# A change to a kernel

A Trainium2 kernel in raw Bass. Each change is traced through the code before it is run; then its result is given, and at the end why.

## The inputs

From the reference program:

~~~python
D_MODEL = 1024
BATCH = 1
SEQ = 256
DEPTH = 1
GRID_W = 64
CTX_LEN = 256
NORM_EPS = 1e-6
ROPE_BASE = 10000.0
MASK_VALUE = -1e30
DA_HEADS = 4
DA_HEAD_DIM = 64
Q_BLOCK = 128
WA_HEADS = 8
WA_KV_HEADS = 2
WA_GROUP = WA_HEADS // WA_KV_HEADS
WA_HEAD_DIM = 64
WINDOW = 128
BAND_BLOCK = WINDOW
QA_COLS = DA_HEADS * 2 * DA_HEAD_DIM
KA_COLS = DA_HEADS * 2 * DA_HEAD_DIM
VA_COLS = DA_HEADS * 2 * DA_HEAD_DIM
QB_COLS = WA_HEADS * WA_HEAD_DIM
KB_COLS = WA_KV_HEADS * WA_HEAD_DIM
VB_COLS = WA_KV_HEADS * WA_HEAD_DIM
IN_COLS = QA_COLS + KA_COLS + VA_COLS + QB_COLS + KB_COLS + VB_COLS
SPLIT_POINTS = [QA_COLS, QA_COLS + KA_COLS, QA_COLS + KA_COLS + VA_COLS,
                QA_COLS + KA_COLS + VA_COLS + QB_COLS,
                QA_COLS + KA_COLS + VA_COLS + QB_COLS + KB_COLS]
DA_OUT = DA_HEADS * 2 * DA_HEAD_DIM
WA_OUT = WA_HEADS * WA_HEAD_DIM
MIX_WIDTH = DA_OUT + WA_OUT
N_EXPERTS = 32
TOP_K = 4
D_EXPERT = 1024
SWIGLU_LIMIT = 7.0
MOBA_HEADS = 8
def setup_inputs(seed=0):
    out = dict(first_inputs(seed))
    for name, value in second_inputs(seed + 1).items():
        if name != "x":
            out[name + "_2"] = value
    return out
def setup_inputs(seed=0):
    import zlib
    import numpy as np
    out = dict(_drawn_inputs(seed))
    spreads = {}
    factors = {'norm1_g': 2.961,
     'lam_k1': 8.0,
     'lam_q2': 8.0,
     'sink': 64.0,
     'b_router': 3.815,
     'b_gate_up': 8.0,
     'b_down': 22.104,
     'norm_mem_2': 3.091,
     'ffn_conv_b_2': 3.446,
     'subln_g': 3.0,
     'swa_sinks_2': 4.478}
    for name, (base, spread) in spreads.items():
        noise = np.random.default_rng([zlib.crc32(name.encode()), seed]).standard_normal(out[name].shape)
        drawn = base * np.exp(spread * noise) if base else spread * noise
        out[name] = __import__('jax').numpy.asarray(drawn.astype(out[name].dtype))
    for name, factor in factors.items():
        out[name] = (out[name] * factor).astype(out[name].dtype)
    return out
~~~

## The kernel

This version passes the check below. Parts that the changes do not touch are left out, as marked.

~~~python
from contextlib import ExitStack
import numpy as np
import concourse.bass as bass
from concourse import mybir
F32 = mybir.dt.float32
F32R = mybir.dt.float32r
I32 = mybir.dt.int32
U32 = mybir.dt.uint32
ALU = mybir.AluOpType
ACT = mybir.ActivationFunctionType
AX = mybir.AxisListType
P = 128
D = 1024
KC = D // P
T = 256
TT = T // P
# ... lines 17 to 20 left out
MEM_SCALE = P ** -0.5
MASKED = -1e30
LAM_INIT = 0.2
N_EXPERTS = 32
TOP_K = 4
SLOTS = 64
ROUNDS_MORE = T // SLOTS - 1
D_EXPERT = 1024
FFN = 2816
FC = FFN // P
SWIGLU_LIMIT = 7.0
SWIGLU_ALPHA = 1.702
NUM_BUCKETS = 32
RING = 6
# ... lines 35 to 45 stand in the diff
         ("conv_w", 132), ("conv_b", 44), ("cvec", 16), ("w_router", 256), ("lam", 256), ("sink", 8),
         ("swa_sink", 8), ("b_router", 32)]
SMALL_AT = {}
SMALL_N = 0
for _name, _width in SMALL:
    SMALL_AT[_name] = (SMALL_N, _width)
    SMALL_N += _width
AT_X = 0
AT_HX = 2048
AT_YT = 6144
# ... lines 56 to 61 left out
AT_XG, AT_SGT, AT_S, AT_SG, AT_SEL = 6144, 7168, 7424, 7680, 7936
AT_KME, AT_VME, AT_BIAS, AT_BGU, AT_BDN = 4096, 5120, 10240, 13312, 15360
AT_G, AT_LIN, AT_SIGM, AT_U, AT_A, AT_AT, AT_Y = 16384, 16896, 17408, 17920, 18432, 18944, 19456
# ... lines 65 to 69 left out
AT_GMB, AT_GSW, AT_GME = 8192, 22272, 4096
# ... lines 71 to 100 left out
def build(nc, io, out):
    ctx = ExitStack()
    with ctx:
# ... lines 104 to 107 left out
        with nc.sbuf_tensor("ring", [P, RING, SLOT], F32) as ring:
            pass
        with nc.sbuf_tensor("ring_r", [P, RING, SLOT], F32R) as ring_r:
# ... lines 111 to 114 left out
        with nc.sbuf_tensor("arena", [P, ARENA], F32) as arena:
            pass
        with nc.sbuf_tensor("arena_r", [P, ARENA], F32R) as arena_r:
# ... lines 118 to 153 left out
        ps = ctx.enter_context(nc.psum_tensor("ps", [P, 8, 512], F32))
        bias_rows = nc.dram_tensor("bias_rows", [16, 512], F32)
        def col(name):
            at, width = SMALL_AT[name]
# ... lines 158 to 168 left out
        def slot(index, a):
            return ring[:, index, :].rearrange("p (a n) -> p a n", a=a)
        ident = col("ident")
# ... lines 172 to 190 left out
        xg, sgt, s_hot = buf(AT_XG, KC, 2 * SLOTS), buf(AT_SGT, T), buf(AT_S, TT, 2, SLOTS)
        sg_hot, esel = buf(AT_SG, TT, 2 * SLOTS), buf(AT_SEL, SLOTS)
        memT, bias = buf(AT_MEM, KC, T), buf(AT_BIAS, 8, 384)
        b_gu, b_dn = buf(AT_BGU, 2 * D_EXPERT), buf(AT_BDN, D)
        g_e, lin_e, sig_e, u_e, a_e = (buf(x, 512) for x in (AT_G, AT_LIN, AT_SIGM, AT_U, AT_A))
        aT_e, y_e = buf(AT_AT, 4, P), buf(AT_Y, 512)
# ... lines 197 to 205 left out
        gate = [buf(AT_GMB, KC, T), buf(AT_GSW, KC, T), buf(AT_GME, KC, T)]
# ... lines 207 to 216 left out
        slot_full = [sem(f"slot_full{i}") for i in range(RING)]
        ada_mm, moe_units, more_units = sem("ada_mm"), sem("moe_units"), sem("more_units")
# ... lines 219 to 256 left out
        class MoeSems:
            def __init__(self, pre):
                self.gather_mm, self.x_ready = sem(pre + "gather_mm"), sem(pre + "x_ready")
                self.s_ready, self.sel_ready = sem(pre + "s_ready"), sem(pre + "sel_ready")
                self.sg_ready, self.h_free = sem(pre + "sg_ready"), sem(pre + "h_free")
                self.g_ready, self.sig_ready = sem(pre + "g_ready"), sem(pre + "sig_ready")
                self.u_ready, self.a_ready = sem(pre + "u_ready"), sem(pre + "a_ready")
                self.at_mm, self.at_ready = sem(pre + "at_mm"), sem(pre + "at_ready")
                self.sgt_mm, self.sgt_ready = sem(pre + "sgt_mm"), sem(pre + "sgt_ready")
                self.y_ready, self.round_done = sem(pre + "y_ready"), sem(pre + "round_done")
# ... lines 267 to 274 stand in the diff
                out_.append(io[stream][at:at + P * n_].rearrange("(p n) -> p n", p=P))
                at += P * n_
            return out_
        w_gu, w_dn = io["w_gate_up"], io["w_down"]
        first, second = units("first", FIRST), units("second", SECOND)
        def unit_dst(index, src):
            return ring[:, index, 0:src.shape[1]]
        def filled(u):
# ... lines 283 to 293 stand in the diff
        COPIED = [i for i, (n, _) in enumerate(JOBS) if n[0] in "kv"]
        EARLY = 10
        MEM_JOB = 4
        BIAS_JOB = 2
        COL_BANKS = (6, 4, 3, 2)
        ROW_BANKS = (5, 7)
        PARTS1 = [(U_IN + u, 512, m) for u in range(4) for m in range(4)] + [(U_IN + 4, 2 * P, m) for m in range(2)]
        N_PARTS1 = len(PARTS1)
        JOB_PARTS = ([(0, 1), (2, 3)] + [(4 + i,) for i in range(4)] + [(8 + i // 2 * 2, 9 + i // 2 * 2) for i in range(4)]
                     + [(12, 13), (14, 15), (16,), (17,), ()])
# ... lines 304 to 354 left out
        def part_of(n, of):
            c, width, i = PARTS[n]
            v = of[:, SLOT_C[c % RING2], :]
            if width is None:
# ... lines 359 to 376 left out
        freed = [(ada_mm, n + 1) for n in range(4)]
        freed += [(proj_mm, 1 + max(LAST_JOB[p] for p in range(N_PARTS1) if PARTS1[p][0] == U_IN + u)) for u in range(5)]
        freed += [(kv_mm, 1), (kv_mm, 3)]
        freed += [(ada_mm, n + 1) for n in range(4, 12)] + [(out_mm, 2), (out_mm, 4), (kv_mm, 4)]
        freed_c = [(br_mm, 4 * (c - V_BR) + 4) if V_BR <= c < V_OUT
                   else (part_mm, 1 + max(n for n, part in enumerate(PARTS) if part[0] == c))
                   for c in range(len(second))]
        @block.sync
        def _(sp):
            def load(u, dst, src):
# ... lines 387 to 395 stand in the diff
                if u == U_IN + 4:
                    sp.dma_start(memT, io["memT"]).then_inc(mem_in, 16)
# ... lines 398 to 426 stand in the diff
            for k in range(KC):
                sp.wait_ge(o_set, k + 1)
                sp.dma_start(out[:, k, :], xT[:, k, :]).then_inc(o_out, 16)
            sp.wait_ge(o_out, 16 * KC)
        def bias_loads(engine, group, landed):
            for qt in range(TT):
                keys, at = P * (qt + 1), P * qt
                for quad in range(4):
                    q_last = P * qt + 32 * quad + 31
                    src = bass.AP(bias_rows, 512 * 8 * group + T - 1 - q_last, [[1, 32], [512, 8], [1, keys]])
                    engine.dma_start(bias[32 * quad:32 * quad + 32, :, at:at + keys], src).then_inc(landed, 16)
        BIAS_LOADS = 4 * TT
        @block.gpsimd
        def _(pool):
# ... lines 441 to 444 left out
            nc.gpsimd.memset(b_gu, 0.0).then_inc(bgu_zero, 1)
# ... lines 446 to 448 left out
        def _(pe):
            def mm(out_, lhsT, rhs, start, stop, **kw):
                return nc.tensor.matmul(out_, lhsT, rhs, start=start, stop=stop, **kw)
            def sum_squares(norm, src, bank, width, k0=0, k1=KC):
                for k in range(k0, k1):
                    pe.wait_ge(sq_set, KC * norm + k + 1)
                    mm(ps[:, bank, 0:width], ones[:], src[:, k % 2, :], k == 0, k == KC - 1).then_inc(sq_used, 1)
            pe.wait_ge(ones_set, 2)
            sum_squares(NORM1, sq, 7, 2 * T)
            def ada_rows(n, bank):
                u = n if n < 4 else U_MOD2 + n - 4
                w = slot(u % RING1, KC)
                pe.wait_ge(slot_full[u % RING1], filled(u))
# ... lines 462 to 468 left out
            def ada_turn(n, bank):
# ... lines 470 to 472 left out
                nc.tensor.transpose(ps[:, bank, 0:P], modrow[:, n % 2, :], ident).then_inc(ada_t, 1)
# ... lines 474 to 481 left out
            def project(n):
# ... lines 483 to 506 left out
                else:
                    wide = T if name[0] == "q" else 2 * T
# ... lines 509 to 584 left out
            def memory_job(n):
# ... lines 586 to 593 left out
                pe.wait_ge(slot_full[u % RING1], filled(u))
# ... lines 595 to 627 left out
            for n in range(4):
                u = U_OUT + n // 2
                w = slot(u % RING1, KC)
                pe.wait_ge(slot_full[u % RING1], filled(u))
# ... lines 632 to 658 left out
            for t in range(TT):
                mm(ps[:, 4, 32 * t:32 * t + 32], col("tri"), chosen[:, t, :], True, t == 0)
                if t:
                    mm(ps[:, 4, 32 * t:32 * t + 32], ones[:], chosen[:, 0, :], False, True)
            for t in range(TT):
                last = mm(ps[:, 4, 64:96], ones[:], chosen[:, t, :], t == 0, t == TT - 1)
            last.then_inc(rank_mm, 1)
            for t in range(TT):
                last = nc.tensor.transpose(ps[0:32, 5, P * t:P * t + P], gates[:, t, 0:N_EXPERTS], ident)
# ... lines 668 to 672 left out
            def start_sums(chunks):
                for m in chunks:
                    mm(ps[:, 4 + m // 2, T * (m % 2):T * (m % 2) + T], b_dn[0:N_EXPERTS, P * m:P * m + P], gates_t[:],
# ... lines 676 to 681 left out
            def round_pe(S, r, first):
                def gather(half):
                    for c in range(4):
                        for t in range(TT):
                            last = mm(ps[:, 2, P * c:P * c + P], hx2tm[:, t, P * (4 * half + c):P * (4 * half + c) + P],
                                      s_hot[:, t].rearrange("p a b -> p (a b)"), t == 0, t == TT - 1)
                    last.then_inc(S.gather_mm, 1)
                def combine():
                    for c in range(4):
                        for half in range(2):
                            m = 4 * half + c
                            rows_ = slice(SLOTS * half, SLOTS * half + SLOTS)
# ... lines 694 to 763 stand in the diff
            round_pe(MAIN, 0, start_sums)
            with if_more(pe):
                pe.sem_inc(more_units, 1)
                with pe.Fori(0, ROUNDS_MORE) as r:
                    round_pe(MORE, r, None)
            def columns(n, o, hi, lo):
                w_hi, w_lo = part_hi(n), part_of(n, ring_r)
                pe.wait_ge(w_lo_set, N_PARTS1 + n + 1)
                for k in range(KC):
                    if n == 0:
# ... lines 774 to 832 left out
            def turn_c(a):
# ... lines 834 to 838 left out
                for c in range(heads):
                    for kt in range(nk):
                        at = P * (nk * c + kt)
# ... lines 842 to 859 left out
            def branch(n):
# ... lines 861 to 865 left out
                pe.wait_ge(slot_full[SLOT_C[(V_BR + b) % RING2]], filled_c(V_BR + b))
# ... lines 867 to 908 left out
            def down(f, m):
                n = 2 * J_DN + f
                return split_product(ps[:, 4 + m // 2, T * (m % 2):T * (m % 2) + T], part_hi(n)[:, m, :],
                                     part_of(n, ring_r)[:, m, :], f_hi[:, f, :], f_lo[:, f, :], f == 0 and m % 2 == 0,
                                     f == FC - 1)
# ... lines 914 to 931 left out
        def _(act):
            A = nc.scalar.activation
            tables = [0]
            def load_table(func):
                at = tables[0]
# ... lines 937 to 968 left out
            def split_hi1(p):
                u = PARTS1[p][0]
                act.wait_ge(slot_full[u % RING1], filled(u))
                if p >= HI_PARTS:
                    act.wait_ge(proj_mm, LAST_JOB[p - HI_PARTS] + 1)
                A(part_hi(p), part1(p, ring), ACT.Copy).then_inc(w_hi_set, 1)
            split_hi1(0)
            for k in range(KC):
                act.wait_ge(hx_x, k + 1)
                A(hx_hi[:, k, 0:T], hx[:, k, 0:T], ACT.Copy).then_inc(h_hi_set, 1)
            for p in range(1, HI_PARTS):
                split_hi1(p)
            for k in range(KC):
                act.wait_ge(hx_c, k + 1)
                A(hx_hi[:, k, T:2 * T], hx[:, k, T:2 * T], ACT.Copy).then_inc(h_hi_set, 1)
# ... lines 984 to 1007 left out
            for n in range(EARLY):
                copy_job(n)
                if n == BIAS_JOB:
                    for g in range(2):
                        act.wait_ge(brow_mm, g + 1)
                        A(brow[0:8, g], ps[0:8, ROW_BANKS[g], :], ACT.Copy).then_inc(brow_set, 1)
# ... lines 1014 to 1025 left out
            def copy_turn(kind, s, c=0):
                act.wait_ge(pt_mm, turn(kind, s, c) + 1)
                src = ps[:, 2, :].rearrange("p (a b) -> p a b", a=4)
                if kind == "y":
                    A(yT[:, 0:4, P * s:P * s + P], src, ACT.Copy, scale=subln_s[:, 0:1]).then_inc(pt_set, 1)
                else:
                    if s >= 2:
                        act.wait_ge(pv_mm, s - 1)
                    A(pT_a[s % 2][:, c], src, ACT.Copy).then_inc(pt_set, 1)
            def copy_memory(n):
                act.wait_ge(kv_mm, n + 1)
                kind, i, _, bank = KV_JOBS[n]
                if kind == "k":
                    A(k_me[:, 2 * i:2 * i + 2], ps[:, bank, :].rearrange("p (a b) -> p a b", a=2),
                      ACT.Copy).then_inc(kv_act, 1)
                else:
                    A(v_me[:, i], ps[:, bank, :], ACT.Copy).then_inc(kv_act, 1)
            for a in range(N_AT + 2):
# ... lines 1044 to 1068 left out
                if a - 2 in (3, 7):
# ... lines 1070 to 1072 left out
                    A(y_da, ps[:, 3, :], ACT.Copy).then_inc(ov_set, 1)
# ... lines 1074 to 1077 left out
                if a - 2 >= N_DA:
                    qt, j = step_a(a - 2)
                    act.wait_ge(pv_mm, a - 1)
                    A(yT[:, 4 + j, P * qt:P * qt + P], ps[:, 3, 0:P], ACT.Copy).then_inc(pv_set, 1)
# ... lines 1082 to 1085 left out
            act.dma_start(b_dn[0:N_EXPERTS], io["b_down"][0]).then_inc(bdn_in, 16)
# ... lines 1087 to 1098 left out
            act.dma_start(b_gu[0:N_EXPERTS], io["b_gate_up"][0]).then_inc(bgu_in, 16)
            for n in range(4):
                act.wait_ge(tm_mm, n + 1)
                A(hx2tm[:, n // 2, 512 * (n % 2):512 * (n % 2) + 512], ps[:, n % 2, :], ACT.Copy).then_inc(tm_set, 1)
                if n == 1:
                    act.wait_ge(top_set, 1)
                    for t in range(TT):
                        A(top_e[:, t], top_v[:, t, 0:TOP_K], ACT.Exp, bias=top_n[:, t:t + 1],
                          accum_out=top_s[:, t:t + 1]).then_inc(tope_set, 1)
            act.wait_ge(gt_mm, 1)
            A(gates_t[:], ps[0:N_EXPERTS, 5, 0:T], ACT.Copy).then_inc(gt_set, 1)
            load_table(ACT.Sigmoid)
            def round_act(S, r):
                A(y_e, small[:, SMALL_AT["cos"][0]:SMALL_AT["cos"][0] + 512], ACT.Copy, scale=0.0).then_inc(S.y_ready, 1)
                A(sgt, cos, ACT.Copy, scale=0.0).then_inc(S.sgt_ready, 1)
                def copy_gather(half, n):
# ... lines 1115 to 1136 stand in the diff
                act.wait_ge(MAIN.round_done, 1)
                with act.Fori(0, ROUNDS_MORE) as r:
                    round_act(MORE, r)
                    act.wait_ge(MORE.round_done, r + 1)
            load_table(ACT.Sqrt)
            def split_hi_part(n):
                act.wait_ge(slot_full[SLOT_C[PARTS[n][0] % RING2]], filled_c(PARTS[n][0]))
                if n >= HI_PARTS:
                    act.wait_ge(part_mm, n - HI_PARTS + 1)
                A(part_hi(n), part_of(n, ring), ACT.Copy).then_inc(w_hi_set, 1)
# ... lines 1147 to 1149 left out
            def copy_c(n):
# ... lines 1151 to 1153 left out
                pair = src.rearrange("p (a b) -> p a b", a=2)
                if name == "gate":
                    A(gate[i // 4][:, 2 * (i % 4):2 * (i % 4) + 2], pair, ACT.Tanh, scale=0.5).then_inc(c_act, 1)
                    return
                if name == "kvsw":
                    for kv in range(2):
                        for half in range(2):
                            A(k_sw[HD * half:HD * half + HD, kv], ps[HD * kv:HD * kv + HD, n % 2, 0:T], ACT.Copy)
                    dst, src = v_sw, ps[:, n % 2, T:2 * T].rearrange("p (a b) -> p a b", a=2)
                elif name == "vmb":
                    dst, src = v_mb[:, :, T * i:T * i + T], pair
                else:
                    to = {"qmb": q_mb, "kmb": k_mb, "qsw": q_sw, "qme": q_me}[name]
                    dst, src = to[:, 2 * i:2 * i + 2], pair
                A(dst, src, ACT.Copy).then_inc(c_act, 1)
            for n in range(HI_PARTS):
                split_hi_part(n)
            for k in range(KC):
# ... lines 1172 to 1175 left out
                A(sq_mix[:, k % 2, T:2 * T], xT[:, k], ACT.Square, scale=col("final_g")[:, k:k + 1]).then_inc(sq_set, 1)
# ... lines 1177 to 1181 left out
            for k in range(KC):
                act.wait_ge(h_set, k + 1)
                A(x_hi[:, k], h[:, k], ACT.Copy).then_inc(h_hi_set, 1)
# ... lines 1185 to 1188 left out
            def copy_turn_c(s):
# ... lines 1190 to 1194 left out
                A(pT_c[s % 2][:, 0:heads, 0:nk, :], ps[:, 2, 0:P * heads * nk].rearrange("p (a b c) -> p a b c", a=heads, b=nk),
                  ACT.Copy).then_inc(c_pts, 1)
            for a in range(N_C + 2):
                if c_filler(a) is None and 1 <= a <= N_C:
                    copy_turn_c(a - 1)
                if a < N_C:
# ... lines 1201 to 1205 left out
                    for c in range(heads):
                        src = s_c[:, b, c, 0:keys] if kind < 2 else ps[:, 4 + 2 * b, 0:keys]
                        A(e_c[:, b, c, 0:keys], src, ACT.Exp, bias=negm[:, b, c:c + 1],
                          scale=MEM_SCALE if kind == 2 else 1.0, accum_out=esum[:, b, c:c + 1]).then_inc(c_exp, 1)
# ... lines 1210 to 1218 left out
                if a >= 2:
                    kind, j, qt, keys, heads = step_c(a - 2)
                    act.wait_ge(c_pv, a - 1)
                    A(oT[kind][:, j, P * qt:P * qt + P], ps[:, 3, 0:P], ACT.Copy).then_inc(c_pvs, 1)
            load_table(ACT.Sqrt)
            split_hi(J_OUT + 1)
            for i in range(4):
                act.wait_ge(mg_set, 4 + i + 1)
                A(x_hi[:, 2 * i:2 * i + 2], merged[:, 2 * i:2 * i + 2], ACT.Copy).then_inc(mg_hi_set, 1)
            for n in range(4):
# ... lines 1229 to 1231 left out
                A(mix[:, 2 * n:2 * n + 2], ps[:, n % 2, :].rearrange("p (a b) -> p a b", a=2),
                  ACT.Copy, scale=0.5).then_inc(mix_set, 1)
# ... lines 1234 to 1242 left out
            for k in range(KC):
                act.wait_ge(h_set, KC + k + 1)
                A(x_hi[:, k], h[:, k], ACT.Copy).then_inc(h_hi_set, 1)
            def hidden_hi(n):
                act.wait_ge(f_set, n + 1)
                A(f_hi[:, 2 * n:2 * n + 2], fT[:, 2 * n:2 * n + 2], ACT.Copy).then_inc(f_hi_set, 1)
            for n in range(FC // 2):
                if n >= 2:
                    act.wait_ge(f_set, n - 1)
                for two in range(2):
                    act.wait_ge(part_mm, done(J_UP + 2 * n + two))
                    for c in range(2):
                        ch = FC * two + 2 * n + c
                        A((u_gate, u_val)[two][n % 2][:, c], ps[:, 2 * (n % 2) + two, T * c:T * c + T], ACT.Identity,
                          bias=col("conv_b")[:, ch:ch + 1],
                          scale=col("conv_w")[:, 88 + ch:89 + ch]).then_inc(tap2_set, 1)
# ... lines 1259 to 1275 left out
        def _(dve):
# ... lines 1277 to 1281 left out
            V.tensor_reduce(lamv[:, 0:2], lamw[:], AX.X, ALU.add).then_inc(lam_set, 1)
# ... lines 1283 to 1317 left out
            def normed_lo(k, half):
                at = slice(T * half, T * half + T)
# ... lines 1320 to 1322 left out
            def modulated(k, half):
                at = slice(T * half, T * half + T)
# ... lines 1325 to 1341 left out
            def rope(n):
                if n in ROPED:
# ... lines 1344 to 1347 left out
                    def wide(x):
                        return x.rearrange("p (a b) -> p a b", a=nt)
# ... lines 1350 to 1374 left out
            def maxima(a):
# ... lines 1376 to 1384 left out
                if a < N_DA:
                    V.tensor_scalar(negm[:, b], mx[:, b], -QK_SCALE, None, ALU.mult).then_inc(max_set, 1)
                else:
                    link(V.scalar_tensor_tensor(mx[:, b], mx[:, b], QK_SCALE, col("sink")[:, 2 * j:2 * j + 2], ALU.mult,
                                                ALU.max))
                    V.tensor_scalar(negm[:, b], mx[:, b], -1.0, None, ALU.mult).then_inc(max_set, 1)
            def normalise(s):
                b = s % 2
                dve.wait_ge(exp_set, 2 * (s + 1))
                if s < N_DA:
# ... lines 1395 to 1397 left out
                    V.scalar_tensor_tensor(e_a[:, b, 0], e_a[:, b, 0], rsum[:, b, 0:1], e_a[:, b, 1], ALU.mult,
                                           ALU.add).then_inc(p_set, 1)
                else:
# ... lines 1401 to 1403 left out
                    for c in range(2):
                        V.tensor_scalar(e_a[:, b, c], e_a[:, b, c], rsum[:, b, c:c + 1], None,
                                        ALU.mult).then_inc(p_set, 1)
            for a in range(N_AT + 1):
# ... lines 1408 to 1420 left out
                if a in (5, 9):
                    dve.wait_ge(osq_set, a // 4)
                    link(V.tensor_reduce(oss[:], heads(o_sq), AX.X, ALU.add))
                    V.tensor_scalar(oss[:], oss[:], 1.0 / P, EPS, ALU.mult, ALU.add).then_inc(oms_set, 1)
                if a in (6, 10):
                    dve.wait_ge(oroot_set, a // 5)
                    link(V.reciprocal(oss[:], oss[:]))
                    V.tensor_tensor(heads(y_da), heads(y_da), oss[:].unsqueeze(2).to_broadcast([P, 4, P]),
                                    ALU.mult).then_inc(yda_set, 1)
# ... lines 1430 to 1432 left out
            for m in range(KC):
                dve.wait_ge(out_mm, m // 2 + 1)
                V.scalar_tensor_tensor(xT[:, m], ps[:, m // 2 % 2, T * (m % 2):T * (m % 2) + T], modcol[:, 16 + m, 0:1],
                                       xT[:, m], ALU.mult, ALU.add).then_inc(x1_set, 1)
# ... lines 1437 to 1440 left out
            V.tensor_tensor(logits[:], ps[:, 3, 0:64].rearrange("p (a b) -> p a b", a=TT),
                            col("b_router").unsqueeze(1).to_broadcast([P, TT, N_EXPERTS]), ALU.add).then_inc(log_set, 1)
# ... lines 1443 to 1446 left out
            V.tensor_scalar(top_n[:], top_v[:, :, 0], -1.0, None, ALU.mult).then_inc(top_set, 1)
# ... lines 1448 to 1467 left out
            for t in range(TT):
                last = V.tensor_reduce(gates[:, t, 0:N_EXPERTS], pick[:, t].rearrange("p k e -> p e k"), AX.X, ALU.add)
# ... lines 1470 to 1472 left out
            link(V.scalar_tensor_tensor(rank[:, :, 0:N_EXPERTS], ps[:, 4, 0:64].rearrange("p (a b) -> p a b", a=TT), 1.0,
                                        chosen[:], ALU.add, ALU.mult))
            link(V.tensor_scalar(rank[:, :, 0:N_EXPERTS], rank[:, :, 0:N_EXPERTS], -1.0, None, ALU.add))
            V.tensor_copy(most_i[:], most[:]).then_inc(most_set, 1)
            reverse32 = [31 - i for i in range(32)]
            def round_dve(S, r, first):
                def one_hots(e0):
                    for t in range(TT):
                        for jj in range(2):
                            last = V.tensor_scalar(s_hot[:, t, jj], col("iota_slot")[:, 0:SLOTS],
                                                   rank[:, t, bass.ds(e0 + jj, 1)], None, ALU.is_equal)
                    last.then_inc(S.s_ready, 1)
                def selector(e):
                    V.tensor_copy(esel, ident[:, bass.ds(e, 1)].to_broadcast([P, SLOTS])).then_inc(S.sel_ready, 1)
                def gated(e, also=None):
                    for t in range(TT):
                        last = V.tensor_scalar(sg_hot[:, t], col("iota_slot"), rank[:, t, bass.ds(e, 1)],
                                               gates[:, t, bass.ds(e, 1)], ALU.is_equal, ALU.mult)
                        if t == 0 and also is not None:
                            last.then_inc(also, 1)
                    last.then_inc(S.sg_ready, 1)
                if S is MORE:
                    V.tensor_scalar(rank[:], rank[:], -float(SLOTS), None, ALU.add).then_inc(S.shifted, 1)
                    dve.wait_ge(S.shifted, r + 1)
                one_hots(0)
                selector(0)
# ... lines 1499 to 1527 stand in the diff
                flat = arena[:, AT_BIAS:AT_BIAS + 8 * 384]
                link(V.stream_shuffle(flat, flat, reverse32))
            round_dve(MAIN, 0, before_experts)
            dve.wait_ge(most_set, 1)
            with dve.If(dve.value_load(most_i[0:1, 0:1], min_val=0, max_val=T) > SLOTS):
                with dve.Fori(0, ROUNDS_MORE) as r:
                    round_dve(MORE, r, None)
            for m in range(KC):
                V.scalar_tensor_tensor(xT[:, m], ps[:, 4 + m // 2, T * (m % 2):T * (m % 2) + T], modcol[:, 40 + m, 0:1],
                                       xT[:, m], ALU.mult, ALU.add).then_inc(x2_pre, 1)
            def split_lo_part(n):
                dve.wait_ge(w_hi_set, N_PARTS1 + n + 1)
                V.tensor_tensor(part_of(n, ring_r), part_of(n, ring), part_hi(n).bitcast(F32),
# ... lines 1541 to 1547 left out
            V.tensor_scalar(fin[:, 0], ps[:, 2, 0:T], 1.0 / D, EPS, ALU.mult, ALU.add).then_inc(fin_ms, 1)
            link(V.tensor_scalar(fin[:, 1], ps[:, 2, 0:T], EPS / D, EPS * EPS, ALU.mult, ALU.add))
            V.scalar_tensor_tensor(nrm[:, 0], ps[:, 2, T:2 * T], 1.0 / D, fin[:, 1], ALU.mult, ALU.add).then_inc(ms_set, 1)
# ... lines 1551 to 1568 left out
            def maxima_c(a):
# ... lines 1570 to 1585 left out
                V.tensor_scalar(negm[:, b, 0:heads], mx[:, b, 0:heads], -MEM_SCALE if kind == 2 else -1.0, None,
                                ALU.mult).then_inc(c_max, 1)
# ... lines 1588 to 1600 left out
            part = [buf(AT_E2 + 512 * b, 2, T) for b in range(2)]
            def merge(n):
# ... lines 1603 to 1607 left out
                V.scalar_tensor_tensor(dst, gate[b][:, chunks], 1.0, src, ALU.add, ALU.mult).then_inc(br_used, 1)
                if b:
# ... lines 1610 to 1612 left out
                    V.tensor_tensor(merged[:, chunks], (gate[0] if b == 1 else merged)[:, chunks], part[n % 2],
                                    ALU.add).then_inc(mg_set, 1)
# ... lines 1615 to 1637 left out
            for k in range(KC + 1):
                if k < KC:
                    times(mix[:, k], mix[:, k], col("mix_post")[:, k:k + 1]).then_inc(y_set, 1)
                if k >= 1:
                    dve.wait_ge(y_set, k)
                    V.tensor_tensor(xT[:, k - 1], xT[:, k - 1], mix[:, k - 1], ALU.add).then_inc(x3_set, 1)
# ... lines 1644 to 1646 left out
            def product(n):
                dve.wait_ge(gelu_set, n + 1)
                dve.wait_ge(conv_set, 2 * n + 2)
                V.tensor_tensor(fT[:, 2 * n:2 * n + 2], gelu, u_val[n % 2], ALU.mult).then_inc(f_set, 1)
# ... lines 1651 to 1654 left out
            for n in range(FC // 2):
                for two in range(2):
                    u = (u_gate, u_val)[two][n % 2]
                    for tap, late in ((1, 1), (0, 2)):
                        for c in range(2):
                            ch = FC * two + 2 * n + c
                            src = ps[:, 2 * (n % 2) + two, T * c:T * c + T]
                            if tap:
                                dve.wait_ge(tap2_set, 4 * n + 2 * two + 2)
# ... lines 1664 to 1713 left out
    half = NUM_BUCKETS // 2
# ... lines 1715 to 1720 left out
def laid_out(plan, weights):
    flat = []
    for name, at, width, n in plan:
        w = weights[name].reshape(-1, P, weights[name].shape[-1])
        part = w[at:at + n // D] if width is None else w[:, :, at:at + width]
        flat.append(part.transpose(1, 0, 2).reshape(-1))
    return np.concatenate(flat)
def kernel(**inputs):
# ... lines 1729 to 1733 left out
    for name, src in (("b_mod", "b_mod"), ("norm1_g", "norm1_g"), ("norm2_g", "norm2_g"), ("final_g", "final_g"),
                      ("mix_pre", "norm_mix_pre_2"), ("mix_post", "norm_mix_post_2"), ("ffn_pre", "norm_ffn_pre_2"),
                      ("ffn_post", "norm_ffn_post_2"), ("mem_g", "norm_mem_2"), ("subln", "subln_g"),
                      ("conv_w", "ffn_conv_w_2"), ("conv_b", "ffn_conv_b_2")):
# ... lines 1738 to 1741 left out
    for name, src in (("sink", "sink"), ("swa_sink", "swa_sinks_2"), ("b_router", "b_router")):
# ... lines 1743 to 1759 left out
    for n, a in arrays.items():
        a = np.ascontiguousarray(a)
        feeds["in_" + n] = a
        io[n] = nc.dram_tensor("in_" + n, a.shape, mybir.dt.from_np(a.dtype), kind="ExternalInput").ap()
# ... lines 1764 to 1767 left out
~~~

## The check

Each version is built for the chip and then run in the instruction-level simulator with its race detector on. The run must end, and the outputs must be finite and agree with the reference within bounds. A version can fail by a data race, a semaphore race, a deadlock, NaN or inf, wrong values, a read of memory that it has not written, or a refusal by the build. The simulator fills memory that was never written with NaN and refuses most reads of bytes that still belong to an earlier tile.

## Change 1, to the kernel above

~~~diff
--- before.py
+++ after.py
@@ -35,11 +35,11 @@
 SLOT = 4096
 RING1 = RING - 2
 RING2 = RING - 1
-SLOT_MOE = (4, 5, 2, 3, 0, 1)
+PAIRS = (4, 2, 0)
 SLOT_C = (4, 2, 3, 0, 1)
 PART = 1024
 HI_PARTS = SLOT // PART
-UNITS_EXPERT = 6
+UNITS_EXPERT = 3
 SMALL = [("ident", 128), ("tri", 128), ("cos", T), ("sin", T), ("wmask", 2 * P), ("iota_slot", 128),
          ("iota_expert", 32), ("b_mod", 48), ("norm1_g", 8), ("norm2_g", 8), ("final_g", 8),
          ("mix_pre", 8), ("mix_post", 8), ("ffn_pre", 8), ("ffn_post", 8), ("mem_g", 8), ("subln", 1),
@@ -267,8 +267,8 @@
                 self.shifted = sem(pre + "shifted")
         MAIN, MORE = MoeSems("m_"), MoeSems("f_")
         more_full = [sem(f"more_full{i}") for i in range(RING)]
-        MAIN.units, MAIN.units0, MAIN.full, MAIN.full0 = moe_units, 0, slot_full, lambda q: filled_moe(q)
-        MORE.units, MORE.units0, MORE.full, MORE.full0 = more_units, 1, more_full, lambda q: 16
+        MAIN.units, MAIN.units0, MAIN.full, MAIN.filled = moe_units, 0, slot_full, lambda q: fills1(PAIRS[q])
+        MORE.units, MORE.units0, MORE.full, MORE.filled = more_units, 1, more_full, lambda q: 0
         def units(stream, plan):
             at, out_ = 0, []
             for _, _, _, n_ in plan:
@@ -283,11 +283,9 @@
             return 16 * (u // RING1 + 1)
         def fills1(at):
             return len(range(at, U_MOE, RING1)) if at < RING1 else 0
-        def filled_moe(q):
-            return 16 * (fills1(SLOT_MOE[q]) + 1)
         def filled_c(c):
             at = SLOT_C[c % RING2]
-            return 16 * (fills1(at) + (N_EXPERTS if at in SLOT_MOE[::2] else 0) + c // RING2 + 1)
+            return 16 * (fills1(at) + (N_EXPERTS if at in PAIRS else 0) + c // RING2 + 1)
         JOBS = ([("qa", 0), ("qa", 1)] + [("ka", i) for i in range(4)] + [("va", i) for i in range(4)]
                 + [("qb", 0), ("qb", 1), ("kb", 0), ("vb", 0), ("vt", 0)])
         ROPED = [i for i, (n, _) in enumerate(JOBS) if n[0] in "qk"]
@@ -387,9 +385,20 @@
                 if u >= RING1:
                     sp.wait_ge(*freed[u - RING1])
                 sp.dma_start(dst, src).then_inc(slot_full[u % RING1], 16)
-            def expert_pair(e, q):
-                at = SLOT_MOE[q]
-                return ring[:, at:at + 2, :].rearrange("p a n -> p (a n)"), w_gu[e, q // 2] if q < 4 else w_dn[e]
+            def pair_of(q, src, full):
+                at = PAIRS[q]
+                sp.dma_start(ring[:, at:at + 2, :].rearrange("p a n -> p (a n)"), src).then_inc(full[at], 16)
+            def stream(units, base, full):
+                def step(e, third):
+                    sp.wait_ge(units, e * UNITS_EXPERT + (base - 2))
+                    pair_of(0, w_gu[e, 1], full)
+                    sp.wait_ge(units, e * UNITS_EXPERT + (base - 1))
+                    pair_of(1, w_dn[e - 1], full)
+                    sp.wait_ge(units, e * UNITS_EXPERT + base)
+                    pair_of(2, third, full)
+                with sp.Fori(1, N_EXPERTS - 1) as e:
+                    step(e, w_gu[e + 1, 0])
+                step(N_EXPERTS - 1, w_dn[N_EXPERTS - 1])
             sp.dma_start(xT, io["xT"]).then_inc(x_in, 16)
             sp.dma_start(hx[:, :, T:2 * T], io["ctxT"]).then_inc(ctx_in, 16)
             for u, src in enumerate(first):
@@ -398,29 +407,26 @@
                 load(u, unit_dst(u % RING1, src), src)
                 if u == U_MOD2 + 1:
                     sp.wait_ge(proj_mm, JOBS.index(("vb", 0)) + 1)
-                    sp.dma_start(*expert_pair(0, 0)).then_inc(slot_full[SLOT_MOE[0]], 16)
-            for q in range(2, UNITS_EXPERT, 2):
-                for at in (SLOT_MOE[q], SLOT_MOE[q + 1]):
+                    pair_of(0, w_gu[0, 0], slot_full)
+            for q, src in ((1, w_gu[0, 1]), (2, w_gu[1, 0])):
+                for at in (PAIRS[q], PAIRS[q] + 1):
                     sp.wait_ge(*freed[max(range(at, U_MOE, RING1))])
-                sp.dma_start(*expert_pair(0, q)).then_inc(slot_full[SLOT_MOE[q]], 16)
-            with sp.Fori(1, N_EXPERTS) as e:
-                for q in range(0, UNITS_EXPERT, 2):
-                    sp.wait_ge(moe_units, e * UNITS_EXPERT + (q + 2 - RING))
-                    sp.dma_start(*expert_pair(e, q)).then_inc(slot_full[SLOT_MOE[q]], 16)
+                pair_of(q, src, slot_full)
+            stream(moe_units, 0, slot_full)
             sp.wait_ge(most_set, 1)
             count = sp.value_load(most_i[0:1, 0:1], min_val=0, max_val=T)
             with sp.If(count > SLOTS):
                 sp.wait_ge(moe_units, UNITS_EXPERT * N_EXPERTS)
                 with sp.Fori(0, ROUNDS_MORE) as r:
-                    with sp.Fori(0, N_EXPERTS) as e:
-                        sp.wait_ge(more_units, r * (UNITS_EXPERT * N_EXPERTS) + e * UNITS_EXPERT + 1)
-                        for q in range(0, UNITS_EXPERT, 2):
-                            sp.dma_start(*expert_pair(e, q)).then_inc(more_full[SLOT_MOE[q]], 16)
+                    sp.wait_ge(more_units, r * (UNITS_EXPERT * N_EXPERTS) + 1)
+                    for q, src in ((0, w_gu[0, 0]), (1, w_gu[0, 1]), (2, w_gu[1, 0])):
+                        pair_of(q, src, more_full)
+                    stream(more_units, r * (UNITS_EXPERT * N_EXPERTS) + 1, more_full)
                 sp.wait_ge(more_units, ROUNDS_MORE * UNITS_EXPERT * N_EXPERTS + 1)
             for c, src in enumerate(second):
                 at = SLOT_C[c % RING2]
                 if c < RING2:
-                    sp.wait_ge(moe_units, UNITS_EXPERT * (N_EXPERTS - 1) + SLOT_MOE.index(at) + 1)
+                    sp.wait_ge(moe_units, UNITS_EXPERT * (N_EXPERTS - 1) + 1 + PAIRS.index(at // 2 * 2))
                 else:
                     sp.wait_ge(*freed_c[c - RING2])
                 sp.dma_start(unit_dst(at, src), src).then_inc(slot_full[at], 16)
@@ -694,70 +700,96 @@
                             last = mm(ps[:, 4 + m // 2, T * (m % 2):T * (m % 2) + T], y_e[rows_, P * c:P * c + P],
                                       sgt[rows_, :], False, False, skip_group_check=True)
                     return last
+                def gathered(p, second_half):
+                    pe.wait_ge(S.x_ready, r * 32 + (p * 2 + 1 + int(second_half)))
+                def biases(e):
+                    pe.wait_ge(S.h_free, r * 33 + (e + 1))
+                    pe.wait_ge(S.sel_ready, r * 33 + (e + 1))
+                    for n in range(2):
+                        for half in range(2):
+                            at = 1024 * half + 512 * n
+                            mm(ps[SLOTS * half:SLOTS * half + SLOTS, n, :], esel, b_gu[:, at:at + 512], True, False)
+                def wide(q, a):
+                    return ring[:, PAIRS[q]:PAIRS[q] + 2, :].rearrange("p a n -> p (a n)").rearrange("p (a n) -> p a n", a=a)
+                def filled_pair(q, fills):
+                    pe.wait_ge(S.full[PAIRS[q]], (r * N_EXPERTS + fills) * 16 + 16 * S.filled(q))
+                def gate_up(j, q, fills, second_half):
+                    w = wide(q, 4)
+                    filled_pair(q, fills)
+                    for kk in range(4):
+                        k = 4 * second_half + kk
+                        for n in range(2):
+                            for half in range(2):
+                                at = 1024 * half + 512 * n
+                                last = mm(ps[SLOTS * half:SLOTS * half + SLOTS, n, :], xg[:, k, SLOTS * j:SLOTS * j + SLOTS],
+                                          w[:, kk, at:at + 512], False, k == KC - 1)
+                    last.then_inc(S.units, 1)
+                def down(q, part):
+                    w = wide(q, KC)
+                    for f in range(4 * part, 4 * part + 4):
+                        for half in range(2):
+                            last = mm(ps[SLOTS * half:SLOTS * half + SLOTS, 3, :],
+                                      aT_e[:, f % 4, SLOTS * (f // 4):SLOTS * (f // 4) + SLOTS],
+                                      w[:, f, 512 * half:512 * half + 512], f == 0, f == KC - 1)
+                    if part:
+                        last.then_inc(S.units, 1)
+                def turn_gates(e):
+                    pe.wait_ge(S.sg_ready, r * 32 + (e + 1))
+                    for t in range(TT):
+                        last = nc.tensor.transpose(ps[:, 3, P * t:P * t + P], sg_hot[:, t, :], ident)
+                    last.then_inc(S.sgt_mm, 1)
+                def turn_hidden(e):
+                    pe.wait_ge(S.a_ready, r * 32 + (e + 1))
+                    for b in range(4):
+                        last = nc.tensor.transpose(ps[:, 2, P * b:P * b + P], a_e[:, P * b:P * b + P], ident)
+                    last.then_inc(S.at_mm, 1)
+                def combined(e):
+                    pe.wait_ge(S.y_ready, r * 33 + (e + 2))
+                    pe.wait_ge(S.sgt_ready, r * 33 + (e + 2))
+                    return combine()
+                def body(e, j, pair):
+                    biases(e)
+                    gate_up(j, 2, e, 0)
+                    combined(e - 2)
+                    turn_gates(e - 1)
+                    turn_hidden(e - 1)
+                    gate_up(j, 0, e + 1, 1)
+                    pe.wait_ge(S.at_ready, r * 32 + e)
+                    if pair is not None:
+                        pe.wait_ge(S.s_ready, r * 17 + (pair + 1))
+                        gather(0)
+                    pe.wait_ge(S.sgt_ready, r * 33 + (e + 1))
+                    filled_pair(1, e + 1)
+                    down(1, 0)
+                    if pair is not None:
+                        gathered(pair, False)
+                        gather(1)
+                    down(1, 1)
+                    if pair is not None:
+                        gathered(pair, True)
                 pe.wait_ge(S.s_ready, r * 17 + 1)
                 gather(0)
                 if first is not None:
                     first(range(4))
-                pe.wait_ge(S.x_ready, r * 34 + 1)
+                gathered(0, False)
                 gather(1)
-                with pe.Fori(0, N_EXPERTS // 2) as i:
-                    for j in range(2):
-                        e = i * 2 + j
-                        pe.wait_ge(S.h_free, r * 33 + (e + 1))
-                        pe.wait_ge(S.sel_ready, r * 33 + (e + 1))
-                        if j == 0:
-                            pe.wait_ge(S.x_ready, r * 34 + (i * 2 + 2))
-                        for n in range(2):
-                            for half in range(2):
-                                at = 1024 * half + 512 * n
-                                mm(ps[SLOTS * half:SLOTS * half + SLOTS, n, :], esel, b_gu[:, at:at + 512], True, False)
-                        for q in range(4):
-                            w = slot(SLOT_MOE[q], 2)
-                            if q % 2 == 0:
-                                pe.wait_ge(S.full[SLOT_MOE[q]], (r * N_EXPERTS + e) * 16 + S.full0(q))
-                            for kk in range(2):
-                                k = 2 * q + kk
-                                for n in range(2):
-                                    for half in range(2):
-                                        at = 1024 * half + 512 * n
-                                        last = mm(ps[SLOTS * half:SLOTS * half + SLOTS, n, :],
-                                                  xg[:, k, SLOTS * j:SLOTS * j + SLOTS], w[:, kk, at:at + 512],
-                                                  False, k == KC - 1)
-                            last.then_inc(S.units, 1)
-                        pe.wait_ge(S.y_ready, r * 33 + (e + 1))
-                        pe.wait_ge(S.sgt_ready, r * 33 + (e + 1))
-                        combine()
-                        pe.wait_ge(S.sg_ready, r * 33 + (e + 1))
-                        for t in range(TT):
-                            last = nc.tensor.transpose(ps[:, 3, P * t:P * t + P], sg_hot[:, t, :], ident)
-                        last.then_inc(S.sgt_mm, 1)
-                        if j == 1:
-                            pe.wait_ge(S.s_ready, r * 17 + (i + 2))
-                            pe.wait_ge(S.at_ready, r * 32 + e)
-                            gather(0)
-                            pe.wait_ge(S.x_ready, r * 34 + (i * 2 + 3))
-                            gather(1)
-                            pe.wait_ge(S.x_ready, r * 34 + (i * 2 + 4))
-                        pe.wait_ge(S.a_ready, r * 32 + (e + 1))
-                        for b in range(4):
-                            last = nc.tensor.transpose(ps[:, 2, P * b:P * b + P], a_e[:, P * b:P * b + P], ident)
-                        last.then_inc(S.at_mm, 1)
-                        pe.wait_ge(S.at_ready, r * 32 + (e + 1))
-                        pe.wait_ge(S.sgt_ready, r * 33 + (e + 2))
-                        for q in range(4, UNITS_EXPERT):
-                            w = slot(SLOT_MOE[q], 4)
-                            if q % 2 == 0:
-                                pe.wait_ge(S.full[SLOT_MOE[q]], (r * N_EXPERTS + e) * 16 + S.full0(q))
-                            for kk in range(4):
-                                f = 4 * (q - 4) + kk
-                                for half in range(2):
-                                    last = mm(ps[SLOTS * half:SLOTS * half + SLOTS, 3, :],
-                                              aT_e[:, f % 4, SLOTS * (f // 4):SLOTS * (f // 4) + SLOTS],
-                                              w[:, kk, 512 * half:512 * half + 512], f == 0, f == KC - 1)
-                            last.then_inc(S.units, 1)
-                pe.wait_ge(S.y_ready, r * 33 + 33)
-                pe.wait_ge(S.sgt_ready, r * 33 + 33)
-                combine().then_inc(S.round_done, 1)
+                gathered(0, True)
+                biases(0)
+                gate_up(0, 0, 1, 0)
+                gate_up(0, 1, 1, 1)
+                with pe.Fori(0, N_EXPERTS // 2 - 1) as i:
+                    body(i * 2 + 1, 1, i + 1)
+                    body(i * 2 + 2, 0, None)
+                body(N_EXPERTS - 1, 1, None)
+                turn_hidden(N_EXPERTS - 1)
+                combined(N_EXPERTS - 2)
+                turn_gates(N_EXPERTS - 1)
+                pe.wait_ge(S.at_ready, r * 32 + N_EXPERTS)
+                pe.wait_ge(S.sgt_ready, r * 33 + (N_EXPERTS + 1))
+                filled_pair(2, N_EXPERTS)
+                down(2, 0)
+                down(2, 1)
+                combined(N_EXPERTS - 1).then_inc(S.round_done, 1)
             def if_more(engine):
                 engine.wait_ge(most_set, 1)
                 return engine.If(engine.value_load(most_i[0:1, 0:1], min_val=0, max_val=T) > SLOTS)
@@ -1115,22 +1147,36 @@
                     act.wait_ge(S.gather_mm, n)
                     A(xg[:, 4 * half:4 * half + 4, :], ps[:, 2, :].rearrange("p (a b) -> p a b", a=4),
                       ACT.Copy).then_inc(S.x_ready, 1)
+                def gate(e):
+                    act.wait_ge(S.g_ready, r * 32 + (e + 1))
+                    A(sig_e, g_e, ACT.Sigmoid, scale=SWIGLU_ALPHA).then_inc(S.sig_ready, 1)
+                def copy_gates(e):
+                    act.wait_ge(S.sgt_mm, r * 32 + (e + 1))
+                    A(sgt, ps[:, 3, 0:T], ACT.Copy).then_inc(S.sgt_ready, 1)
+                def copy_hidden(e):
+                    act.wait_ge(S.at_mm, r * 32 + (e + 1))
+                    A(aT_e, ps[:, 2, :].rearrange("p (a b) -> p a b", a=4), ACT.Copy).then_inc(S.at_ready, 1)
+                def copy_down(e, unit):
+                    act.wait_ge(S.units, (r * N_EXPERTS + e) * UNITS_EXPERT + (unit + S.units0))
+                    A(y_e, ps[:, 3, :], ACT.Copy).then_inc(S.y_ready, 1)
+                def body(e, pair):
+                    copy_gates(e - 1)
+                    copy_hidden(e - 1)
+                    gate(e)
+                    if pair is not None:
+                        for half in range(2):
+                            copy_gather(half, r * 32 + (pair * 2 + (half + 1)))
+                    copy_down(e - 1, 5)
                 for half in range(2):
-                    copy_gather(half, r * 34 + (half + 1))
-                with act.Fori(0, N_EXPERTS // 2) as i:
-                    for j in range(2):
-                        e = i * 2 + j
-                        act.wait_ge(S.g_ready, r * 32 + (e + 1))
-                        A(sig_e, g_e, ACT.Sigmoid, scale=SWIGLU_ALPHA).then_inc(S.sig_ready, 1)
-                        act.wait_ge(S.sgt_mm, r * 32 + (e + 1))
-                        A(sgt, ps[:, 3, 0:T], ACT.Copy).then_inc(S.sgt_ready, 1)
-                        if j == 1:
-                            for half in range(2):
-                                copy_gather(half, r * 34 + (i * 2 + (half + 3)))
-                        act.wait_ge(S.at_mm, r * 32 + (e + 1))
-                        A(aT_e, ps[:, 2, :].rearrange("p (a b) -> p a b", a=4), ACT.Copy).then_inc(S.at_ready, 1)
-                        act.wait_ge(S.units, (r * N_EXPERTS + e) * UNITS_EXPERT + (UNITS_EXPERT + S.units0))
-                        A(y_e, ps[:, 3, :], ACT.Copy).then_inc(S.y_ready, 1)
+                    copy_gather(half, r * 32 + (half + 1))
+                gate(0)
+                with act.Fori(0, N_EXPERTS // 2 - 1) as i:
+                    body(i * 2 + 1, i + 1)
+                    body(i * 2 + 2, None)
+                body(N_EXPERTS - 1, None)
+                copy_hidden(N_EXPERTS - 1)
+                copy_gates(N_EXPERTS - 1)
+                copy_down(N_EXPERTS - 1, 3)
             round_act(MAIN, 0)
             act.wait_ge(most_set, 1)
             with act.If(act.value_load(most_i[0:1, 0:1], min_val=0, max_val=T) > SLOTS):
@@ -1499,29 +1545,33 @@
                 gated(0, S.h_free)
                 if first is not None:
                     first()
-                with dve.Fori(0, N_EXPERTS // 2) as i:
-                    for j in range(2):
-                        e = i * 2 + j
-                        if j == 0:
-                            dve.wait_ge(S.gather_mm, r * 34 + (i * 2 + 2))
-                            one_hots(i * 2 + 2)
-                        dve.wait_ge(S.units, (r * N_EXPERTS + e) * UNITS_EXPERT + (4 + S.units0))
-                        hidden = ps[:, 0:2, :].rearrange("p n (f two) -> p n f two", two=2)
-                        two_banks = lambda x: x.rearrange("p (n f) -> p n f", n=2)
-                        V.tensor_scalar(two_banks(g_e), hidden[:, :, :, 0], SWIGLU_LIMIT, None,
-                                        ALU.min).then_inc(S.g_ready, 1)
-                        V.tensor_scalar(two_banks(lin_e), hidden[:, :, :, 1], -SWIGLU_LIMIT, SWIGLU_LIMIT, ALU.max,
-                                        ALU.min).then_inc(S.h_free, 1)
-                        selector(e + 1)
-                        dve.wait_ge(S.h_free, r * 33 + (e + 2))
-                        V.scalar_tensor_tensor(u_e, lin_e, 1.0, g_e, ALU.add, ALU.mult).then_inc(S.u_ready, 1)
-                        dve.wait_ge(S.sig_ready, r * 32 + (e + 1))
-                        dve.wait_ge(S.u_ready, r * 32 + (e + 1))
-                        V.tensor_tensor(a_e, u_e, sig_e, ALU.mult).then_inc(S.a_ready, 1)
-                        dve.wait_ge(S.sgt_mm, r * 32 + (e + 1))
-                        gated(e + 1)
-                dve.wait_ge(S.gather_mm, r * 34 + 34)
-                dve.wait_ge(S.sg_ready, r * 33 + 33)
+                def expert(e, unit):
+                    dve.wait_ge(S.units, (r * N_EXPERTS + e) * UNITS_EXPERT + (unit + S.units0))
+                    hidden = ps[:, 0:2, :].rearrange("p n (f two) -> p n f two", two=2)
+                    two_banks = lambda x: x.rearrange("p (n f) -> p n f", n=2)
+                    V.tensor_scalar(two_banks(g_e), hidden[:, :, :, 0], SWIGLU_LIMIT, None, ALU.min).then_inc(S.g_ready, 1)
+                    V.tensor_scalar(two_banks(lin_e), hidden[:, :, :, 1], -SWIGLU_LIMIT, SWIGLU_LIMIT, ALU.max,
+                                    ALU.min).then_inc(S.h_free, 1)
+                    selector(e + 1)
+                    dve.wait_ge(S.h_free, r * 33 + (e + 2))
+                    V.scalar_tensor_tensor(u_e, lin_e, 1.0, g_e, ALU.add, ALU.mult).then_inc(S.u_ready, 1)
+                    dve.wait_ge(S.sig_ready, r * 32 + (e + 1))
+                    dve.wait_ge(S.u_ready, r * 32 + (e + 1))
+                    V.tensor_tensor(a_e, u_e, sig_e, ALU.mult).then_inc(S.a_ready, 1)
+                def next_pair(p):
+                    dve.wait_ge(S.gather_mm, r * 32 + p * 2)
+                    one_hots(p * 2)
+                next_pair(1)
+                expert(0, 2)
+                with dve.Fori(0, N_EXPERTS // 2 - 1) as i:
+                    expert(i * 2 + 1, 4)
+                    gated(i * 2 + 1)
+                    next_pair(i + 2)
+                    expert(i * 2 + 2, 4)
+                    gated(i * 2 + 2)
+                expert(N_EXPERTS - 1, 4)
+                gated(N_EXPERTS - 1)
+                dve.wait_ge(S.sg_ready, r * 32 + 32)
                 dve.wait_ge(S.round_done, r + 1)
             def before_experts():
                 dve.wait_ge(bias_in, 16 * BIAS_LOADS)
~~~

### Trace

1. Hunks in order.
- Constants: `PAIRS = (4, 2, 0)` replaces `SLOT_MOE`; `UNITS_EXPERT` goes from 6 to 3.
- Sems: `full0` becomes `filled`; `filled_moe` goes, and `filled_c` tests `PAIRS`.
- SP: `pair_of`, `stream` and `step` rotate three ring pairs through gate-up half 0, half 1 and down; the `second` waits are rewritten.
- PE: the expert loop is software-pipelined. `body(e)` does the gate-up of e and the down of e-1, on banks 0-1 (hidden), 2 (gather, transposes), 3 (gates, down) and 4-7 (combine).
- ACT: the order becomes `copy_gates(e - 1)`, `copy_hidden(e - 1)`, `gate(e)`, gathers, `copy_down(e - 1, 5)`; x_ready counts go from 34 to 32 per round.
- DVE: `expert(e, unit)`, `next_pair`, `gated` moved; the wait on `sgt_mm` before `gated` is removed.

2. Units emitted by PE in MAIN (r = 0). `gate_up` ends with `last.then_inc(S.units, 1)`; `down` increments only `if part:`. Before the loop, `gate_up(0, 0, 1, 0)` gives 1 and `gate_up(0, 1, 1, 1)` gives 2. `body(1)` gives 3 (half 0 of e=1), 4 (half 1) and 5 (down of 0). `body(2)` gives 6, 7, 8. In general `body(e)` gives 3e, 3e+1, 3e+2. `body(31)` gives 93, 94, 95 and the last `down(2, 1)` gives 96. The total of 96 equals `UNITS_EXPERT * N_EXPERTS`.

3. SP against those counts. `step(e)` waits `e * 3 - 2`, which is the unit of half 1 of expert e-1, the last reader of pair 0; then it loads `w_gu[e, 1]`. For e=1 that is 1, half 0 of expert 0, which did read pair 0. It next waits 3e-1, the down of e-2 in pair 1 (e=1: 2, half 1 of expert 0, which read pair 1), and loads `w_dn[e - 1]`. Finally 3e is half 0 of e in pair 2, and `w_gu[e + 1, 0]` goes in. For e=31 the third is `w_dn[31]` after 93, read by `down(2, 0)`. Each refill follows the last reader.

4. Fill counts. `body(1)` reads pair 2 with fills 1, pair 0 with fills 2 and pair 1 with fills 2. Pair 2's first fill is `w_gu[1, 0]`; pair 0's second is `w_gu[1, 1]`; pair 1's second is `w_dn[0]`. At the end `filled_pair(2, 32)`: one initial fill plus 31 steps make 32. `16 * fills1(at)` accounts for earlier loads into slots 2 and 0, and gives 0 for slot 4. Each pair keeps at most one load in flight because its next load follows a unit whose matmuls waited for the previous full count, so no partial counts mix.

5. DVE waits on units. The line is `dve.wait_ge(S.units, (r * N_EXPERTS + e) * UNITS_EXPERT + (unit + S.units0))`. `expert(0, 2)` waits 2: right, both halves of expert 0. The loop calls `expert(i * 2 + 1, 4)`, so for i=0, e=1 the threshold is 1*3+4 = 7. The hidden of expert 1 is ready at 4 by step 2. Does waiting for 7 merely delay, or can 7 never come? Value 7 is emitted by `body(2)`'s second `gate_up`, so PE must get through `body(1)` and the start of `body(2)` while DVE is held.

6. PE in `body(1)` with `expert(1)` not run. `biases(1)` needs h_free 2: `gated(0, S.h_free)` gives 1 and `expert(0)` gives 2. sel_ready 2: `selector(0)` and `selector(1)`. `combined(-1)` needs y_ready 1 and sgt_ready 1, both from the zeroing copies. `turn_gates(0)` needs sg_ready 1, `turn_hidden(0)` needs a_ready 1; both come. Units reach 4. at_ready 1 comes from `copy_hidden(0)`. s_ready 2 comes from `next_pair(1)`, whose gather_mm wait is 2, met before the loop. `gather(0)` is issued, sgt_ready 2 comes from `copy_gates(0)`, and `down(1, 0)` runs. Then `gathered(1, False)` waits x_ready 3.

7. Who supplies x_ready 3? ACT in `body(1, 1)`: `copy_gates(0)`, `copy_hidden(0)`, then `gate(1)` before `copy_gather`. `gate(1)` waits g_ready 2, and g_ready is incremented only in `expert`. `expert(0)` gave 1; the second comes from `expert(1)`, held at units ≥ 7. The cycle is therefore: DVE waits units 7 with the value at 4; ACT waits g_ready 2 from DVE; PE waits x_ready 3 from ACT before `down(1, 1)`.

8. Could another increment break it? MAIN's units go up only in `gate_up` and `down` on PE; `pe.sem_inc(more_units, 1)` touches MORE only. Even without the gather, `biases(2)` needs h_free 3, which `expert(1)` also gives, so the loop would close there too. The ACT offset shows the convention: `copy_down(e - 1, 5)` gives 3(e-1)+5 = 3e+2, the right down unit, with e-1 as base. `expert` passes e with 4, three units too many. The closing value `expert(31, 4)` asks for 97, above the total of 96, so it could not be satisfied in MAIN whatever the schedule.

9. Races before the stall. `turn_hidden(0)` rewrites bank 2 after `gathered(0, True)`, so ACT's copies have finished. `turn_gates(0)` and `down(1, 0)` share bank 3, but the sgt_ready 2 wait puts the ACT read between them. `copy_gates(0)` overwrites `sgt` after sgt_mm 1, issued behind `combined(-1)`; the Trainium skill's TensorE page states that matmuls start and complete in program order, so the reads are over. `gather(0)` follows both gate-up halves of expert 1, and the xg copy never runs. `biases(1)` overwrites banks 0-1 after h_free 2, behind both DVE reads. `esel` is rewritten after units 2, past `biases(0)`.

10. The removed `sgt_mm` wait before `gated(1)`: `turn_gates(0)` precedes unit 4 in PE order, and `expert(1)` waits beyond that, so `sg_hot` is not overwritten early. It is never reached in any case.

11. Build legality: no new engine or memory pairing appears. Register expressions such as `e * UNITS_EXPERT + (base - 2)` resemble earlier ones with a negative constant (`q + 2 - RING`). Whether the builder detects the cycle or the simulator stops does not alter the class.

12. Weighing: the threshold of 7 at `expert(1, 4)` is unreachable on every schedule and is met in the first pipelined expert of the MAIN round, before any output is written. No earlier race, unwritten read or refusal was found in the printed lines. The forecast is a deadlock among DVE, ACT and PE, with SP also stuck in `stream`, at its wait for 5 units.

Verdict before the run: it deadlocks (chance of passing: 3 in 100).

### Result

The version deadlocked.

~~~text
DeadlockException: Deadlock detected!
simulate(): machine quiescent with 43 timeline(s) still parked — deadlock:
  core 0 I-2112: parked on SemWait { wait: SyncWait { sync_type: semaphore, id: 212, ant_name: Some("m_x_ready"), wait_mode: sem_ge_reg, wait_value: None, wait_reg: Some("PE_tmp_2109") }, receive_overhead_ns: 29 }
  core 0 I-323: parked on SemWait { wait: SyncWait { sync_type: semaphore, id: 190, ant_name: Some("c_max"), wait_mode: sem_ge_imm, wait_value: Some(8), wait_reg: None }, receive_overhead_ns: 8 }
  core 0 I-6863: parked on SemWait { wait: SyncWait { sync_type: semaphore, id: 217, ant_name: Some("m_g_ready"), wait_mode: sem_ge_reg, wait_value: None, wait_reg: Some("Activation_tmp_6860") }, receive_overhead_ns: 8 }
[cut]
~~~

## Trying a fix

Steps 5 to 8 found it: PE is parked on m_x_ready, ACT on m_g_ready, because expert(i * 2 + 1, 4) waits for 7 while m_units stands at 4. All three calls with 4 need 3e+1, so unit 1; copy_down's 5 and 3 are right.

~~~diff
--- before.py
+++ after.py
@@ -1565,10 +1565,10 @@
                 expert(0, 2)
                 with dve.Fori(0, N_EXPERTS // 2 - 1) as i:
-                    expert(i * 2 + 1, 4)
+                    expert(i * 2 + 1, 1)
                     gated(i * 2 + 1)
                     next_pair(i + 2)
-                    expert(i * 2 + 2, 4)
+                    expert(i * 2 + 2, 1)
                     gated(i * 2 + 2)
-                expert(N_EXPERTS - 1, 4)
+                expert(N_EXPERTS - 1, 1)
                 gated(N_EXPERTS - 1)
                 dve.wait_ge(S.sg_ready, r * 32 + 32)
~~~

Threshold 3e+1 is the second gate-up half of e, issued before PE needs anything from expert(e), so g_ready, the gathers and the down can follow. It also comes after turn_gates(e - 1), turn_hidden(e - 1) and biases(e), which protects sg_hot, a_e and esel. The new risk is a race or miscount in the later bodies that the stall hid; the printed counts close at 96 units, 32 x_ready and 17 s_ready, also with units0 of MORE. Chance of passing: 88 in 100.

The patched version passed the check.

The pass confirms that units of 1 in the three calls cure the stall in MAIN and leave no other fault that the check finds; a chip run was not made. No order is added and nothing of the change is given up. The three edits were not tested one by one. The cause's "because expert(i * 2 + 1, 4) waits for 7 while m_units stands at 4" misnames the semaphore: `MAIN.units` is `moe_units`.

## Why change 1 failed

A threshold that counts another engine's increments of 1 must, where this wait alone orders the pair, be at least the count at the producing instruction, in the order in which that engine now emits them, and in any case no higher than that engine can reach before it needs, directly or through a third engine, what the waiter does after the wait. The rule comes from the code's own counts. Before the change PE emitted all six units of expert e in a row, so `6e + 4` was exactly its last gate-up unit. A chip would hang too (not run): the Trainium skill's page on debugging hangs lists an unsatisfiable set of semaphore waits as a cause.

The trace in hindsight. The forecast was right. Steps 5 to 7 decided it, and they hold. Recounting gives the same figures: 96 units in all, 97 asked by `expert(31, 4)`, and SP held at 5 in `step(2)`. Step 11 left open whether the builder or the simulator would find the cycle; the simulator reported it. Its remark that register expressions "resemble earlier ones" is borne out by the removed `(q + 2 - RING)` line, and the version did get through to simulation. In the patched version the wait removed in step 10 is still covered, since `turn_gates(e - 1)` precedes unit 3e + 1 in PE order.

To carry over. When a software-pipelined rewrite moves a producer's increments across iterations, recount each consumer's threshold from the new emission order, and check that the producer can reach each threshold without anything that the consumer does after that wait. A last threshold above the total ever emitted is a sure sign of a fault, but one below the total can deadlock too, as 7 does here.
